# A change to a kernel

A Trainium2 kernel in raw Bass. Each change is traced through the code before it is run; then its result is given, and at the end why.

## The inputs

From the reference program:

~~~python
D_MODEL = 1024
BATCH = 1
SEQ = 512
DEPTH = 1
CHUNK = 64
N_META = 16
PAD = CHUNK - N_META
A_KDIM = 128
A_HEADS = D_MODEL // A_KDIM
A_FDIM = A_HEADS * A_KDIM
A_WIDTH = D_MODEL // 2
A_VDIM = A_WIDTH // A_HEADS
POOL_WINDOWS = (2, 4, 8, 16)
B_GROUPS = 4
B_WIDTH = D_MODEL // 2
B_GDIM = B_WIDTH // B_GROUPS
N_BRANCH = 2
SPLITS = (A_FDIM, 2 * A_FDIM, 2 * A_FDIM + A_WIDTH, 2 * A_FDIM + 2 * A_WIDTH,
          2 * A_FDIM + 2 * A_WIDTH + B_WIDTH, 2 * A_FDIM + 2 * A_WIDTH + B_WIDTH + D_MODEL)
IN_COLS = 2 * A_FDIM + 2 * A_WIDTH + B_WIDTH + N_BRANCH * D_MODEL
D_FF = ((8 * D_MODEL // 3 + 127) // 128) * 128
CONV_W = 3
EPS = 1e-6
BLOCK_Q = 128
RMS_EPS = 1e-6
MLA_HEADS = 16
MLA_Q_RANK = 256
MLA_KV_RANK = 128
MLA_NOPE_DIM = 64
MLA_ROPE_DIM = 32
MLA_V_DIM = 64
MLA_WIDTH = MLA_HEADS * MLA_V_DIM
MLA_SCALE = 1.0 / math.sqrt(MLA_NOPE_DIM + MLA_ROPE_DIM)
ROPE_THETA = 10000.0
FOX_HEADS = 16
FOX_HEAD_DIM = 64
FOX_WIDTH = FOX_HEADS * FOX_HEAD_DIM
def setup_inputs(seed=0):
    out = dict(first_inputs(seed))
    for name, value in second_inputs(seed + 1).items():
        if name != "x":
            out[name + "_2"] = value
    return out
def setup_inputs(seed=0):
    import zlib
    import numpy as np
    out = dict(_drawn_inputs(seed))
    spreads = {}
    factors = {'b_f': 8.0, 'conv_b': 7.901}
    for name, (base, spread) in spreads.items():
        noise = np.random.default_rng([zlib.crc32(name.encode()), seed]).standard_normal(out[name].shape)
        drawn = base * np.exp(spread * noise) if base else spread * noise
        out[name] = __import__('jax').numpy.asarray(drawn.astype(out[name].dtype))
    for name, factor in factors.items():
        out[name] = (out[name] * factor).astype(out[name].dtype)
    return out
~~~

## The kernel

This version passes the check below. Parts that the changes do not touch are left out, as marked.

~~~python
from contextlib import ExitStack
import numpy as np
import concourse.bass as bass
from concourse import mybir
F32 = mybir.dt.float32
F32R = mybir.dt.float32r
BF16 = mybir.dt.bfloat16
U8 = mybir.dt.uint8
ALU = mybir.AluOpType
ACT = mybir.ActivationFunctionType
AX = mybir.AxisListType
P = 128
D = 1024
KT = D // P
NM = 16
SEQ = 512
T = NM + SEQ
HALF = T // 2
# ... lines 19 to 25 left out
PADC = 16
# ... lines 27 to 32 left out
HEADS = 16
ROPE = 32
NOPE = 64
QW = NOPE + ROPE
DV = 64
QB = SEQ // P
MLA_SCALE = 1.0 / float(np.sqrt(QW))
# ... lines 40 to 81 left out
        self.mode, self.slot, self.first, self.last, self.name = mode, slot, first, last, name
# ... lines 83 to 89 left out
        self.slot, self.before = [], []
# ... lines 91 to 93 left out
    def unit(self, parts, kt, cols, own_place=False):
# ... lines 95 to 113 left out
def make_plan():
    pl = Plan()
    n = 0
    def two(names, w, col0, x, kt=KT, mode="full", slots=(0, 1)):
# ... lines 118 to 189 left out
    pl.ukv = pl.unit([("w_ukv_2", i) for i in range(2)], 1, 2048)
    pl.uq = [pl.unit([("w_uq", 8 * i)], 2, 1024) for i in range(2)]
    pl.next_slot = pl.slot[pl.uq[0]]
# ... lines 193 to 217 left out
    for kind, x in order:
# ... lines 219 to 221 left out
        pl.piece((kind, x), unit_of[kind], 128 * (x % 2), KT, "z", "real" if kind == "xq" else "full",
                 slot=1 if kind == "xq" and x < 2 else 0)
# ... lines 224 to 234 left out
def build_program(nc: bass.Bass, a, out):
    pl = make_plan()
    NU = len(pl.units)
    ctx = ExitStack()
    with ctx:
        def at(name, shape, dt, offset):
            size = int(np.prod(shape[1:])) * {F32: 4, F32R: 4, BF16: 2, U8: 1}[dt]
            return nc.alloc_sbuf_tensor_at(name, shape, dt, offset=offset), offset + size
        def sem(name):
            return ctx.enter_context(nc.semaphore(name))
# ... lines 245 to 264 left out
        A = (o + 31) // 32 * 32
        B = A + KT * T * 4
        C = B + 2 * KT * T * 4
# ... lines 268 to 292 left out
        MIXHI = e
# ... lines 294 to 308 left out
        wphi, e2 = at("wphi", [P, 512], F32R, A)
        wpraw, _ = at("wpraw", [P, 512], F32, e2)
        wplo, e2 = at("wplo", [P, 512], F32R, e2)
# ... lines 312 to 319 left out
        oahi, e2 = at("oahi", [P, 4, T], F32R, C + 10240)
        oalo, e2 = at("oalo", [P, 4, T], F32R, e2)
        hT2, _ = at("hT2", [P, KT, T], F32, AVOFF)
        mixhi, e2 = at("mixhi", [P, KT, T], F32R, MIXHI)
        mixlo, e2 = at("mixlo", [P, KT, T], F32R, e2)
# ... lines 325 to 348 left out
        nrb, e = at("nrb", [P, T], F32, N0 + 4 * T * 4)
        assert e <= nc.sbuf_usable_end, e
        htok, e = at("htok", [P, QB, D], F32, C)
        vtok, e = at("vtok", [P, 5, D], F32, e)
# ... lines 353 to 375 stand in the diff
        r1, e2 = at("r1", [P, SEQ], F32, e2)
        assert e2 <= e + 3 * T * 4
# ... lines 378 to 395 left out
        e2 = YOFF + 2 * (1344 + 14 * P) * 4
        fq = [at(f"fq{i}", [P, SEQ], F32, e2 + i * SEQ * 4)[0] for i in range(2)]
        fk, e2 = at("fk", [P, T], F32, e2 + 2 * SEQ * 4)
# ... lines 399 to 403 left out
        PS = ctx.enter_context(nc.psum_tensor("PS", [P, 8, 512], F32))
        el = small[:, 0:8].rearrange("p (h c) -> p h c", h=2)
        lb, omlb, lbe, epst, fbias = small[:, 8:16], small[:, 16:24], small[:, 24:40], small[:, 40:41], small[:, 41:42]
# ... lines 407 to 442 left out
        mixhi_ready, mixz_ready = sem("mixhi_ready"), sem("mixz_ready")
# ... lines 444 to 450 stand in the diff
        fmixhi, fmix = sem("fmixhi"), sem("fmix")
        fin_sq, fin_sum, fin_rstd, fin_out, out_done = sem("fin_sq"), sem("fin_sum"), sem("fin_rstd"), sem("fin_out"), sem("out_done")
        class Norm:
            def __init__(self, name, src, K, n, width, sqb, ztb, rbb, gain, dst, lhs=None):
                self.src, self.K, self.n, self.width = src, K, n, width
# ... lines 456 to 467 left out
        norm1 = Norm("n1", h_src, KT, T, D, None, zt, None, "norm1", zpair)
# ... lines 469 to 479 stand in the diff
        normk = Norm("nk", lambda k: cqT[:, 2, :], 1, T, 128, nsq, nzt, crb[1], "kvn", lambda k: (ckhi[:, :], cklo[:, :]))
        class Attn:
            def __init__(self, name, row, rs):
                self.row, self.rs = row, rs
                self.s_done, self.m_ready = sem(name + "s_done"), sem(name + "m_ready")
# ... lines 485 to 488 left out
                self.e_ready, self.v_moved = sem(name + "e_ready"), sem(name + "v_moved")
        mla, fox = Attn("mla_", rowm, rsm), Attn("fox_", rowf, rsf)
# ... lines 491 to 494 left out
        def acc_real(name, rows=slice(0, P), n=SEQ):
            return PS[rows, BANK[pl.tile[name][0]], 0:n]
# ... lines 497 to 503 left out
        def tile_done(eng, name):
            eng.wait_ge(pe_mark, pl.tile[name][1])
        def tile_free(ins, name):
            ins.then_inc(acc_free[pl.tile[name][0]], 1)
        def tile_freed(eng, name):
            slot, _, uses = pl.tile[name]
            eng.wait_ge(acc_free[slot], uses + 1)
# ... lines 511 to 534 left out
        def U(name, i=0):
            return pl.unit_of[name][i]
# ... lines 537 to 543 left out
        first_of, end_of = {}, {}
        for u, ahead in zip(seq, seq[2:]):
# ... lines 546 to 552 stand in the diff
                     ("pool_scale", 0, "pscale"), ("norm2_g", 0, "norm2"), ("final_norm_g", 0, "final"),
                     ("pre_norm_g_2", 0, "pre"), ("mla_q_norm_g_2", 0, "qn"), ("mla_kv_norm_g_2", 0, "kvn"),
                     ("conv_w", 1, "convw"), ("conv_b", 1, "convb"))
        PRM_DMAS = 16 * (len(ROW_LOADS) - 1)
        def row_load(name, half, dst):
            src = a[name]
# ... lines 559 to 585 left out
        def _(sp):
            sp.dma_start(xm[:, :], a["meta_tokens"]).then_inc(x_in, 16)
            for i in range(QB):
                sp.dma_start(xt[:, i, :], a["x"][0, P * i:P * (i + 1), :]).then_inc(xt_in[i], 16)
            def dram(name):
                t = a[name]
                return t if len(t.shape) == 2 else t.rearrange("l k n -> (l k) n")
            def load(u):
                parts, kt, cols = pl.units[u]
                s = pl.slot[u]
                if pl.before[u] is not None:
# ... lines 597 to 602 stand in the diff
                        dst = raw[s][:, :].rearrange("p (k h c) -> p k h c", k=2, h=8)
                        hs = slice(part[1], part[1] + 8)
                        for k in range(2):
                            for d0, s0, n in ((0, 0, QW), (96, NOPE + 16, 16), (112, NOPE, 16)):
# ... lines 607 to 616 left out
                    if name == "w_pool":
                        src = a["w_pool"][0].rearrange("g c d -> c g d")
                        dst = raw[s][:, 0:512].rearrange("p (g d) -> p g d", g=4)
                    else:
# ... lines 621 to 626 stand in the diff
                if u == 1:
                    for name, half, dst in ROW_LOADS[1:]:
                        sp.dma_start(*row_load(name, half, dst)).then_inc(prm_in, 16)
                if u == 2:
                    sp.dma_start(cstage[:, 0:P], a["c_causal"]).then_inc(const_in, 16)
                    sp.dma_start(cstage[:, P:P + HEADS], a["c_pick"]).then_inc(const_in, 16)
                    sp.dma_start(cstage[:, P + HEADS:], a["c_level"]).then_inc(const_in, 16)
                    sp.dma_start(inv_n[:, :], a["c_inv"]).then_inc(const_in, 16)
                    sp.dma_start(emask[:, :], a["c_ends"]).then_inc(const_in, 16)
# ... lines 636 to 638 left out
                if u == spill_at:
                    sp.wait_ge(norm1.z_ready, KT)
                    sp.dma_start(hspill, hT[:, :, :].rearrange("p k t -> p (k t)")).then_inc(spilled, 16)
# ... lines 642 to 647 left out
        def _(pool):
# ... lines 649 to 666 left out
            pool.wait_ge(pe_mark, pl.tile[("dn", 7)][1])
            nc.gpsimd.dma_start(trig[:, :, :], a["c_trig"]).then_inc(late_in, 16)
# ... lines 669 to 674 stand in the diff
                    if x >= 2:
                        pool.wait_ge(A.o_ready, x // 2)
# ... lines 677 to 680 left out
                for h in range(HEADS + 2):
                    if h >= 2:
                        if h < HEADS:
                            pool.wait_ge(A.g_turned, 4 * (h - 1))
                        spread_row(h - 2)
# ... lines 686 to 691 stand in the diff
                          .then_inc(A.e_ready, 1)
            pool.wait_ge(v_cleared, 1)
            for i in range(1, QB):
                for j in range(2):
# ... lines 696 to 701 stand in the diff
            gather_ends(fox)
            pool.wait_ge(fox.o_done, KT)
            nc.gpsimd.dma_start(gpost[:, :], a["post_norm_g_2"].broadcast_to([P, D])).then_inc(late_in, 16)
        @block.tensor
        def _(pe):
            mm, tr = nc.tensor.matmul, nc.tensor.transpose
            X = {"z": (zhi, zlo), "ob": (obhi, oblo), "oa": (oahi, oalo), "g": (ghi, glo), "cq": (cqhi, cqlo),
# ... lines 709 to 738 left out
            def gemm_steps(name, free=True):
# ... lines 740 to 742 left out
                parts, kt, cols = pl.units[p.unit]
                s = pl.slot[p.unit]
                pe.wait_ge(w_lo, p.unit + 1)
                slot, _, uses = pl.tile[name]
                if p.first and uses and free:
                    pe.wait_ge(acc_free[slot], uses)
                W = [t[:, 0:kt * cols].rearrange("p (k c) -> p k c", k=kt)
                     for t in (hi[s], lo[s])]
                def step(k, terms=((0, 0), (0, 1), (1, 0)), end=(1, 0), banks=(0, 1)):
                    for w, x in terms:
                        first = p.first and k == 0 and w == 0 and x == 0
                        last = p.last and k == p.kt - 1 and (w, x) == end
                        if p.mode == "values":
                            rows = KEYS[p.k0]
                            lhs = (ckhi, cklo)[x][:, P * p.k0:P * p.k0 + rows]
                            rhs = (hi, lo)[w][s][:, D + 512 * p.col:D + 512 * (p.col + 1)]
                            outs = [(PS[0:rows, BANK[slot], :], lhs, rhs)]
                        elif p.mode == "keys":
                            lhs = (hi, lo)[w][s][:, P * p.col:P * (p.col + 1)]
                            outs = [(PS[:, BANK[slot], 0:HALF], lhs,
                                     (ckhi, cklo)[x][:, HALF * p.k0:HALF * (p.k0 + 1)])]
                        elif p.mode == "tokens":
                            lhs = X["mx"][x][:, k, P * p.k0:P * p.k0 + P]
                            outs = [(PS[:, 2 * slot, 0:256], lhs, W[w][:, k, :])]
                        else:
                            lhs = W[w][:, k, p.col:p.col + P]
# ... lines 769 to 780 left out
                            else:
                                t0 = NM if p.mode == "real" and p.x != "g" else 0
# ... lines 783 to 835 left out
            def turn_values(src, j, turned, copied, tile_name, tiles):
# ... lines 837 to 839 left out
                m0, t0 = tiles
# ... lines 841 to 844 left out
            def rec_step(p, i):
                b = 9 * p
                if i == 0:
# ... lines 848 to 851 left out
                    for hh in range(2):
                        for c in range(4):
                            t0, n = chunk(c)
# ... lines 855 to 857 left out
                if 1 <= i <= 7:
# ... lines 859 to 877 left out
                    for hh in range(2):
                        for c in range(1, 5):
                            t0, n = chunk(c)
# ... lines 881 to 899 left out
                    if i <= 4:
                        c = i - 1
                        t0, n = chunk(c)
# ... lines 903 to 913 left out
                if i == 8:
                    pe.wait_ge(s_ready, 4 * p + 4)
                    q, k = qf[p % 2], kf[p % 2]
                    for hh in range(2):
                        mm(PS[0:NM, 6, 64 + 16 * hh:80 + 16 * hh], k[:, hh, 0:NM], q[:, hh, 0:NM], start=True, stop=True)
                        for c in range(1, 5):
                            t0, n = chunk(c)
# ... lines 921 to 929 left out
                for c in range(5):
                    t0, n = chunk(c)
# ... lines 932 to 1011 left out
            for k in range(KT):
                pe.wait_ge(h1_lo, k + 1)
                ends = [step(k) for step in pair_steps]
                if k == 3:
                    pe.wait_ge(fadd, 2 * (KT - 1))
                    mm(PS[:, 6, :], ones[:, :], suma[:, :], start=True, stop=True).then_inc(fsum_done, 1)
                    mm(PS[:, 7, :], ones[:, :], sumb[:, :], start=True, stop=True).then_inc(fsum_done, 1)
# ... lines 1019 to 1025 stand in the diff
            for i in range(5):
                for j in range(2):
# ... lines 1028 to 1031 left out
            def scores(A, h, i):
                if 4 * h + i >= 2:
                    pe.wait_ge(A.m_ready, 4 * h + i - 1)
                if i == 0:
# ... lines 1036 to 1043 stand in the diff
                if i == 3:
                    cuts = [(PS[:, 5, 0:264], 0), (PS[:, 6, 0:264], 264)]
# ... lines 1046 to 1056 stand in the diff
                ins.then_inc(A.s_done, 1)
            def turn(A, h, g):
                if g == 0:
                    if A is fox and h == 0:
                        tile_freed(pe, ("xq", 1))
                    pe.wait_ge(A.p_exp, 4 * h + 4)
                done = A.pt_a if g % 2 == 0 else A.pt_v
                if 2 * h + g // 2:
                    pe.wait_ge(done, 2 * h + g // 2)
# ... lines 1066 to 1068 left out
                if g == 3:
                    pe.wait_ge(A.e_ready, 4 * h + 4)
# ... lines 1071 to 1100 left out
            def attention(A, project, between, at, fill):
                for h in range(HEADS + 2):
                    project(h)
                    if h < HEADS:
                        scores(A, h, 0)
                        scores(A, h, 1)
                    if h >= 3 and h % 2 == 1:
                        weigh(A, h // 2 - 1)
                    elif A is mla and h >= 2:
                        turn_residual(h // 2 - 1)
                    fill(h, 0)
                    for i in range(4):
                        if i == at(h):
                            between(h)
                        if 1 <= h <= HEADS:
                            turn(A, h - 1, i)
                        if h < HEADS and i < 2:
                            scores(A, h, i + 2)
                        fill(h, i + 1)
            def mla_project(h):
                for x in ([0, 1] if h == 0 else [h + 1]):
                    if x < HEADS:
                        gemm(("mq", x), normq.z_ready if x == 0 else None)
                    if x == 0:
                        gemm(("mk", 0, 0))
                        gemm(("mk", 0, 1))
                if h == 0:
                    for n in (("mv", 3, 1), ("mv", 4, 0), ("mv", 4, 1)):
                        tile_freed(pe, n)
# ... lines 1130 to 1136 stand in the diff
            def mla_fill(h, i):
                for x, k in MZ_STEPS.get((h, i), ()):
                    if k == 0:
                        portion[0] = gemm_steps(("mz", x))
# ... lines 1141 to 1146 left out
            pe.wait_ge(mla.pt_a, 2 * HEADS)
            pe.wait_ge(mla.pt_v, 2 * HEADS)
# ... lines 1149 to 1219 left out
        def _(act):
            steps, table = [0], [None]
            def A_(out_, in_, func, **kw):
                if func in (ACT.Silu, ACT.Sigmoid):
                    table[0] = func
                assert func not in (ACT.Exp, ACT.Ln) or table[0] == "log_exp"
                return nc.scalar.activation(out_, in_, func, **kw)
# ... lines 1227 to 1230 left out
            def tick(ins):
                steps[0] += 1
                ins.then_inc(act_step, 1)
# ... lines 1234 to 1236 left out
            def w_high(*units):
                for u in units:
                    assert u == n_high[0], (u, n_high)
                    n_high[0] += 1
                    _, kt, cols = pl.units[u]
                    s_ = pl.slot[u]
                    act.wait_ge(w_landed[s_], landed_at[u])
                    A_(hi[s_][:, 0:kt * cols], raw[s_][:, 0:kt * cols], ACT.Copy).then_inc(w_hi, 1)
# ... lines 1245 to 1343 left out
            for name, hooks in order:
# ... lines 1345 to 1357 left out
                src = acc_full(name) if kind in ("v", "f", "pin") else acc_late(name)
# ... lines 1359 to 1435 left out
            for k in range(KT):
# ... lines 1437 to 1439 left out
                A_(zhi[:, k, NM:T], hT[:, k, NM:T], ACT.Copy, scale=g12[:, k:k + 1]).then_inc(h1_hi, 1)
# ... lines 1441 to 1445 left out
                A_((qb[k % 2] if k else sumb)[:, :], hT[:, k, NM:T], ACT.Square, scale=col("final", k)).then_inc(fsq, 1)
# ... lines 1447 to 1449 left out
                if k == 4:
# ... lines 1451 to 1453 left out
                    A_(rm[:, :], rm[:, :], ACT.Exp, scale=-0.5).then_inc(meta_step, 1)
                if k == 5:
                    act.wait_ge(meta_step, M_Z)
# ... lines 1457 to 1469 stand in the diff
                tile_done(act, n)
                if i == QB:
                    act.wait_ge(v_cleared, 1)
                tile_free(A_(dst, acc_real(n, slice(0, rows)), ACT.Copy), n)
            w_high(pl.ukv)
            tile_freed(act, ("ckv", 0))
            norm_sq(normk, 0)
            norm_rb(normk)
            tile_freed(act, ("cq", 0))
# ... lines 1479 to 1484 stand in the diff
            norm_rb(normq)
            v_out(1, 0)
            v_out(2, 0)
            for k in range(2):
# ... lines 1489 to 1496 stand in the diff
                settle()
                tick(A_(f1, f0, ACT.Abs))
                settle()
                tick(A_(f1, f1, ACT.Exp, scale=-1.0))
                settle()
                A_(f1, f1, ACT.Ln, bias=ones[0:HEADS, 0:1]).then_inc(fl_abs, 1)
            def k_out(x, b):
                n, cols = ("mk", x, b), slice(HALF * b, HALF * (b + 1))
# ... lines 1505 to 1512 stand in the diff
                    project(h)
                    for i in range(4):
                        if h < HEADS:
                            act.wait_ge(A.m_ready, 4 * h + i + 1)
                            s = 4 * (h % 2) + i
                            x = Pm[h % 2][:, ATT_OFF[i]:ATT_OFF[i] + ATT_N[i]]
                            A_(x, x, ACT.Exp, bias=negmax[:, s:s + 1], scale=-1.0,
                               accum_out=rowsum[:, s:s + 1]).then_inc(A.p_exp, 1)
                        if i == 1:
                            if A is mla and h >= 2 and h % 2 == 0:
                                k = h // 2 - 1
                                act.wait_ge(ht_turned, k + 1)
                                A_(htok[:, :, P * k:P * (k + 1)], PS[:, 7, :].rearrange("p (i c) -> p i c", i=QB),
                                   ACT.Copy).then_inc(ht_copied, 1)
                            ahead(h)
                        if 1 <= h <= HEADS and i in (1, 3):
                            x, g = h - 1, i - 1
                            act.wait_ge(A.g_turned, 4 * x + g + 1)
                            if x >= 2:
                                act.wait_ge(A.o_done, x // 2)
                            A_(PT[x % 2][:, G_COL[g]:G_COL[g] + G_N[g]], PS[:, 2, 0:G_N[g]], ACT.Copy)\
                                .then_inc(A.pt_a, 1)
                        if i == 2:
                            after(h)
            def mla_project(h):
# ... lines 1538 to 1554 stand in the diff
                    tile_done(act, (kind, k))
                    if k >= 2:
                        act.wait_ge(ygt, KT * b + k - 1)
                    tile_free(A_(nsq[k % 2][:, 0:SEQ], acc_real((kind, k)), ACT.Silu), (kind, k))
                    act.wait_ge(ygt, KT * b + k + 1)
                    A_(yhi[:, k, :], nzt[k % 2][:, 0:SEQ], ACT.Copy).then_inc(yhi_r, 1)
# ... lines 1561 to 1566 left out
            def mx2_high(k):
                act.wait_ge(mix2_ready, k + 1)
                A_(mx2hi[:, k, :], mix2[:, k, :], ACT.Copy).then_inc(fmixhi, 1)
# ... lines 1570 to 1651 left out
        def _(dve):
            V = nc.vector
            steps = [0]
            def tick(ins):
                steps[0] += 1
                ins.then_inc(dve_step, 1)
# ... lines 1658 to 1660 left out
            def w_low(*units):
                for u in units:
                    assert u == n_low[0], (u, n_low)
                    n_low[0] += 1
                    _, kt, cols = pl.units[u]
                    s_, n_ = pl.slot[u], kt * cols
                    dve.wait_ge(w_hi, u + 1)
                    V.tensor_tensor(lo[s_][:, 0:n_], raw[s_][:, 0:n_], hi[s_][:, 0:n_].bitcast(F32), ALU.subtract)\
                     .then_inc(w_lo, 1)
# ... lines 1670 to 1766 left out
            def rec_step(p, i, part=None):
# ... lines 1768 to 1782 left out
                def sub(x):
# ... lines 1784 to 1793 left out
                    tl, tr_, _, shape = level_views(t, x - 1)
# ... lines 1795 to 1901 left out
            def pool_prep(g, between=lambda: None):
                W_, w = T + PADC, POOL_WINDOWS[g]
                tile_freed(dve, ("pin", g))
                src = pin[:, g, :]
# ... lines 1906 to 1914 left out
                c0 = PADC + w - 1
# ... lines 1916 to 2085 left out
            for j in range(4):
# ... lines 2087 to 2110 left out
                if j == 2:
# ... lines 2112 to 2119 left out
                    V.tensor_tensor(zlo[:, :, 0:NM], zm[:, :, :], zhi[:, :, 0:NM].bitcast(F32), ALU.subtract)\
                     .then_inc(meta_step, 1)
            w_low(U(("cq", 0)))
# ... lines 2123 to 2134 stand in the diff
            def q_latent(k):
                n = ("cq", k)
                tile_done(dve, n)
                tile_free(V.tensor_tensor(cqT[:, k, NM:T], acc_real(n), nrb[:, NM:T], ALU.mult), n)
# ... lines 2139 to 2152 left out
            tile_freed(dve, ("kpe", 0))
            r_ = slice(64, P)
            t1, t2 = PT[0][r_, 0:T], PT[0][r_, T:2 * T]
            for i in range(2):
# ... lines 2157 to 2164 stand in the diff
            norm_split(normk)
            q_latent(1)
            v_out(0, 0)
            w_low(pl.uq[0])
            tile_freed(dve, ("cq", 1))
# ... lines 2170 to 2184 stand in the diff
                            if h >= 2 and i == 0:
                                dve.wait_ge(A.g_turned, 4 * (h - 1))
                            cut = halves if i == 3 else lambda t: t
                            V.tensor_tensor_reduce(out=cut(Pm[h % 2][:, ATT_OFF[i]:ATT_OFF[i] + ATT_N[i]]),
                                                   in0=s_view(i), in1=cut(cmask[:, T - ATT_N[i]:T]), op0=ALU.add,
                                                   op1=ALU.min, scale=1.0, scalar=3.0e38,
                                                   accum_out=negmax[:, s:s + 1]).then_inc(A.m_ready, 1)
                        if i == 1:
                            if 1 <= h <= HEADS:
                                x = h - 1
                                dve.wait_ge(A.p_exp, 4 * x + 4)
                                if x >= 2:
                                    dve.wait_ge(A.g_turned, 4 * (x - 1))
                                s = 4 * (x % 2)
                                V.reciprocal(Pe[x % 2][:, NM::2 * NM], rowsum[:, s:s + 4]).then_inc(A.r_ready, 1)
                            ahead(h)
                            between(h)
                        if i == 3 and h >= 3 and h % 2 == 1:
                            p = h // 2 - 1
                            dve.wait_ge(A.o_done, p + 1)
                            dve.wait_ge(A.r_spread, 128 * (p + 1))
                            V.tensor_tensor(omla[:, p, :], PS[:, 7, :], A.rs[:, :], ALU.mult).then_inc(A.o_ready, 1)
                        if 1 <= h <= HEADS and i >= 2:
                            x, g = h - 1, 2 * i - 3
                            dve.wait_ge(A.g_turned, 4 * x + g + 1)
                            if x >= 2:
                                dve.wait_ge(A.o_done, x // 2)
                            ins = V.tensor_copy(PT[x % 2][:, G_COL[g]:G_COL[g] + G_N[g]], PS[:, 3, 0:G_N[g]])
                            if g == 3:
                                tick(ins)
                                if x >= 2:
                                    dve.wait_ge(A.r_spread, 64 * (x - 1))
                                V.tensor_copy(A.row[x % 2][:, :], PS[:, 3, P:2 * P]).then_inc(A.row_ready, 1)
                                ins = V.tensor_tensor(
                                    PT[x % 2][:, G_END:G_END + 4 * NM].rearrange("p (i c) -> p i c", i=QB),
                                    PS[:, 3, 2 * P - NM:2 * P].unsqueeze(1).broadcast_to([P, QB, NM]),
                                    emask[:, :].rearrange("p (i c) -> p i c", i=QB), ALU.mult)
                            ins.then_inc(A.pt_v, 1)
            def gate_sums(i):
                f0, f1 = fgt[0:HEADS, 0, :], fgt[0:HEADS, 1, :]
                settle()
                if i == 0:
                    dve.wait_ge(fl_abs, 1)
# ... lines 2228 to 2238 left out
                elif i == 6:
                    tick(V.tensor_tensor(nch[32:32 + HEADS, :], f0, nch[0:HEADS, :].bitcast(F32), ALU.subtract))
                elif i == 7:
                    tick(V.tensor_copy(nch[64:P, :], nch[0:64, :].bitcast(F32)))
# ... lines 2243 to 2254 stand in the diff
                                           in1=r1[:, :], op0=ALU.mult, op1=ALU.mult).then_inc(h1_ready, 1)
                    dve.wait_ge(h1_ready, k + 1)
                    V.scalar_tensor_tensor(out=nzt[k % 2][:, NM:T], in0=hT[:, k, NM:T], scalar=col("pre", k),
                                           in1=nrb[:, NM:T], op0=ALU.mult, op1=ALU.mult).then_inc(z2_t, 1)
                elif 2 <= h <= HEADS:
                    k = h // 2 - 1
                    dve.wait_ge(z2_hi, k + 1)
                    V.tensor_tensor(zlo[:, k, NM:T], nzt[k % 2][:, NM:T], zhi[:, k, NM:T].bitcast(F32),
                                    ALU.subtract).then_inc(z2_lo, 1)
# ... lines 2264 to 2267 left out
            def q_out(x):
                n = ("mq", x)
# ... lines 2270 to 2283 stand in the diff
                    tile_freed(dve, (kind, k))
# ... lines 2285 to 2335 left out
            def split_lo(h):
# ... lines 2337 to 2340 left out
                V.tensor_tensor(xqa[i][o, :], q[r, :], xqa[i][r, :].bitcast(F32), ALU.subtract).then_inc(fox_lo, 1)
                V.tensor_copy(xqb[i][o, :], pick[o, h:h + 1].bitcast(F32).broadcast_to([64, SEQ])).then_inc(fox_lo, 1)
                dve.wait_ge(fox_hi, 4 * h + 4)
                V.tensor_tensor(xkb[i][r, :], fk[r, :], xka[i][r, :].bitcast(F32), ALU.subtract).then_inc(fox_lo, 1)
            def fox_project(h):
                if h == 0:
# ... lines 2347 to 2353 stand in the diff
            dve.wait_ge(late_in, 48)
            for j in range(4):
                cols = slice(256 * j, 256 * (j + 1))
                for i in range(QB):
                    n = ("fin", j, i)
                    dve.wait_ge(fin_sq, QB * j + i + 1)
                    if j == 3:
                        V.tensor_reduce(ssum[:, i:i + 1], fsum[:, 4 * i:4 * i + 4], AX.X, ALU.add).then_inc(fin_sum, 1)
# ... lines 2362 to 2364 left out
                    if j == 3:
                        tile_freed(dve, n)
                        dve.wait_ge(fin_rstd, i + 1)
                        for half in store_parts(i):
                            V.scalar_tensor_tensor(out=mtok[:, i, half], in0=mtok[:, i, half], scalar=ssum[:, i:i + 1],
                                                   in1=htok[:, i, half], op0=ALU.mult, op1=ALU.add).then_inc(fin_out, 1)
# ... lines 2371 to 2386 left out
~~~

## The check

Each version is built for the chip and then run in the instruction-level simulator with its race detector on. The run must end, and the outputs must be finite and agree with the reference within bounds. A version can fail by a data race, a semaphore race, a deadlock, NaN or inf, wrong values, a read of memory that it has not written, or a refusal by the build. The simulator fills memory that was never written with NaN and refuses most reads of bytes that still belong to an earlier tile. The race detector takes semaphore waits and drains, with what follows from them, as order. Queue order serves between TensorE's matmuls and transposes, except in the row-tile case below; on another engine it does not order a compute instruction's write after an earlier compute instruction's read, whatever the distance. It also counts as data races, when nothing orders them, two engines on one PSUM bank and 32-partition quadrant, reads included; two matmuls from different row tiles of one tiling mode into one bank and quadrant; and two Pool instructions in which different Q7 cores both read or both write the same 16 partitions, the cores being counted from each operand's start partition. A wait on an engine's compute instruction covers its earlier compute instructions. Most reads of SBUF or PSUM bytes last written under another tensor's name are refused, padding included.

## Change 1, to the kernel above

~~~diff
--- before.py
+++ after.py
@@ -353,23 +353,31 @@
         YOFF = e
         crb = [at(f"crb{i}", [P, T], F32, e + i * T * 4)[0] for i in range(2)]
         kps, _ = at("kps", [P, T], F32, e + 10752 + 2 * T * 4)
-        r1l, e2 = at("r1l", [P, SEQ], F32, e + 17920)
+        r1l, e2 = at("r1l", [P, SEQ], F32, e + 17408)
         r2t, e2 = at("r2t", [P, SEQ], F32, e2)
         r2s, e2 = at("r2s", [P, SEQ], F32, e2)
         Pm = [at(f"Pm{i}", [P, 1344], F32, e + i * 1344 * 4)[0] for i in range(2)]
         e += 2 * 1344 * 4
-        PT = [at(f"PT{i}", [P, 14 * P], F32, e + i * 14 * P * 4)[0] for i in range(2)]
-        Pe = [at(f"Pe{i}", [P, P], F32, e + (i + 1) * 14 * P * 4 - P * 4)[0] for i in range(2)]
+        PT = [at(f"PT{i}", [P, 1344], F32, e + i * 1344 * 4)[0] for i in range(2)]
+        Pe = [at(f"Pe{i}", [P, P], F32, e + (26 + i) * P * 4)[0] for i in range(2)]
         e += 2 * 14 * P * 4
         cqhi, e = at("cqhi", [P, 2, T], F32R, e)
         cqlo, e = at("cqlo", [P, 2, T], F32R, e)
         ckhi, e = at("ckhi", [P, T], F32R, e)
         cklo, e = at("cklo", [P, T], F32R, e)
-        qh = [at(f"qh{i}", [P, SEQ], F32, e + i * SEQ * 4)[0] for i in range(2)]
+        qhi = [at(f"qhi{i}", [P, SEQ], F32R, e + i * SEQ * 4)[0] for i in range(2)]
         e += 2 * SEQ * 4
-        kh = [at(f"kh{i}", [P, T], F32, e + i * T * 4)[0] for i in range(2)]
+        khi = [at(f"khi{i}", [P, T], F32R, e + i * T * 4)[0] for i in range(2)]
         e += 2 * T * 4
-        kh += [at(f"kh{2 + i}", [P, T], F32, e + (1 + i) * T * 4)[0] for i in range(2)]
+        khi += [at(f"khi{2 + i}", [P, T], F32R, e + (1 + i) * T * 4)[0] for i in range(2)]
+        lo_of, hi_of = (lambda u: 16512 + pl.slot[u] * 16384), (lambda u: 16512 + pl.slot[u] * 16384 + 8192)
+        qsum = [at(f"qsum{i}", [P, SEQ], F32, hi_of(pl.ukv) + 4 * D + i * SEQ * 4)[0] for i in range(2)]
+        qlo = [at(f"qlo{i}", [P, SEQ], F32R, hi_of(pl.ukv) + 4 * D + i * SEQ * 4)[0] for i in range(2)]
+        klo_a = [at("kloa0", [P, T], F32R, lo_of(pl.ukv) + 4 * D)[0], at("kloa1", [P, T], F32R, YOFF + 21504)[0]]
+        klo_b = [at(f"klob{i}", [P, T], F32R, at_(pl.uq[0]))[0] for i, at_ in enumerate((lo_of, hi_of))]
+        klo_c = [at(f"kloc{i}", [P, T], F32R, at_(pl.uq[1]))[0] for i, at_ in enumerate((lo_of, hi_of))]
+        klo = [*klo_a, *klo_c, *klo_a, *klo_b, *klo_a, *klo_b, *klo_a, *klo_c]
+        K_SUM, K_HIGH, K_LOW, K_SECOND, K_FOURTH, K_LAST = 1, 3, 5, 9, 11, 13
         trig, e = at("trig", [P, 3, T], F32, e)
         rowm = [at(f"rowm{i}", [P, P], F32, e + i * P * 4)[0] for i in range(2)]
         rsm, e2 = at("rsm", [P, SEQ], F32, e + 4 * P * 4)
@@ -444,7 +452,8 @@
         c_ready, silu_ready, ghi_ready, g_ready = sem("c_ready"), sem("silu_ready"), sem("ghi_ready"), sem("g_ready")
         h1_ready, meta_turned, h1_meta = sem("h1_ready"), sem("meta_turned"), sem("h1_meta")
         ht_turned, ht_copied = sem("ht_turned"), sem("ht_copied")
-        fl_abs, kr_ready = sem("fl_abs"), sem("kr_ready")
+        fl_abs, kr_step = sem("fl_abs"), sem("kr_step")
+        q_hi, q_lo, k_hi = sem("q_hi"), sem("q_lo"), sem("k_hi")
         fox_hi, fox_lo = sem("fox_hi"), sem("fox_lo")
         xv_turned, xv_copied = sem("xv_turned"), sem("xv_copied")
         ygt, yhi_r, y_ready = sem("ygt"), sem("yhi_r"), sem("y_ready")
@@ -469,11 +478,10 @@
         norm2 = Norm("n2", h_src, KT, T, D, nsq, nzt, nrb, "norm2", zpair)
         fsq, fadd, fsum_done, meta_step = sem("fsq"), sem("fadd"), sem("fsum_done"), sem("meta_step")
         M_SQUARED, M_SPREAD, M_SUMMED, M_ROOT, M_Z, M_HIGH, M_LOW = range(1, 8)
-        r1sq, r2in, r2log, r1_log, r1_ready, rz_ready = (sem("r1sq"), sem("r2in"), sem("r2log"), sem("r1_log"),
-                                                          sem("r1_ready"), sem("rz_ready"))
+        r2in, roots_step = sem("r2in"), sem("roots_step")
+        R1_LOG, R1_SQUARE, R2_LOG, RZ_READY, R2_READY, R1_READY = range(1, 7)
         h1_hi, h1_lo = sem("h1_hi"), sem("h1_lo")
         v_cleared, e_cleared = sem("v_cleared"), sem("e_cleared")
-        r2_ready = sem("r2_ready")
         z2_t, z2_hi, z2_lo = sem("z2_t"), sem("z2_hi"), sem("z2_lo")
         normq = Norm("nq", lambda k: cqT[:, k, :], 2, T, 256, nsq, nzt, crb[0], "qn",
                      lambda k: (cqhi[:, k, :], cqlo[:, k, :]))
@@ -546,7 +554,7 @@
             more = (ahead, pl.pool_unit) if ahead == U(("og", 0)) else (ahead,)
             first_of[by_unit[u][0]] = more
             end_of[by_unit[u][-1]] = more
-        MZ_AT = {2: (pl.uq[1],), 10: (U(("mz", 0)),), 15: (U(("mz", 2)),), 16: (U(("mz", 4)),)}
+        MZ_AT = {5: (pl.uq[1],), 13: (U(("mz", 0)),), 16: (U(("mz", 2)),), 17: (U(("mz", 4)),)}
         XU_AT = {1: (U(("xk", 2)),), 3: (U(("xq", 4)),), 5: (U(("xk", 4)),), 7: (U(("xq", 6)),), 9: (U(("xk", 6)),),
                  11: (U(("xz", 0)),), 13: (U(("xz", 2)),), 15: (U(("xz", 4)),)}
         ROW_LOADS = (("norm1_g", 0, "norm1"), ("lb_logits", 0, "lb0"), ("b_f", 0, "bf"), ("head_norm_g", 0, "head"),
@@ -597,6 +605,8 @@
                     sp.wait_ge(pe_mark, pl.unit_end[pl.before[u]])
                 if u == pl.pool_unit:
                     sp.wait_ge(spilled, 16)
+                if u in SCORES_READ:
+                    sp.wait_ge(mla.s_done, 4 * SCORES_READ[u])
                 for part in parts:
                     if part[0] == "w_uq":
                         src = a["w_uq_2"][0].rearrange("(k p) (h c) -> p k h c", p=P, c=QW)
@@ -621,6 +631,7 @@
                         src = dram(name)[row0:row0 + kt * P, col0:col0 + n].rearrange("(k p) c -> p k c", p=P)
                         dst = raw[s][:, 0:kt * cols].rearrange("p (k c) -> p k c", k=kt)[:, :, d0:d0 + n]
                     sp.dma_start(dst, src).then_inc(w_landed[s], 16)
+            SCORES_READ = {pl.uq[1]: 4, U(("mz", 0)): 12, U(("mz", 2)): HEADS}
             spill_at = 3
             for u in range(NU):
                 load(u)
@@ -669,6 +680,23 @@
             def move_ends(A):
                 for i in range(QB - 1):
                     nc.gpsimd.dma_start(vtok[32 * i:32 * i + NM, QB, :], vtok[0:NM, i + 1, :]).then_inc(A.v_moved, 16)
+            def rope_rows(h):
+                done = {0: K_LOW, 3: K_SECOND, 11: K_FOURTH}[h]
+                pool.wait_ge(mla.e_ready, 4 * h + 3)
+                pool.wait_ge(q_lo, h + 2)
+                pairs = [(dst, klo_a[1]) for dst in (klo_b if h == 3 else klo_c)]
+                if h == 0:
+                    pool.wait_ge(kr_step, K_LOW)
+                    pairs = [(khi[2], khi[0]), (khi[3], khi[0])] + pairs
+                else:
+                    tile_done(pool, ("mq", h + 1))
+                for n, (dst, src) in enumerate(pairs):
+                    nc.gpsimd.tensor_copy(dst[64:P, :], src[64:P, :]).then_inc(kr_step, 1)
+                    pool.wait_ge(kr_step, done + n + 1)
+            def query_low(x):
+                pool.wait_ge(q_hi, x + 1)
+                nc.gpsimd.tensor_tensor(qlo[x % 2][:, :], qsum[x % 2][:, :], qhi[x % 2][:, :].bitcast(F32), ALU.subtract)\
+                  .then_inc(q_lo, 1)
             def gather_ends(A):
                 def spread_row(x):
                     pool.wait_ge(A.row_ready, x + 1)
@@ -686,6 +714,10 @@
                     if h >= HEADS:
                         continue
                     for i in range(QB):
+                        if A is mla and i == 2 and h + 1 < HEADS:
+                            query_low(h + 1)
+                        if A is mla and i == 3 and h in (0, 3, 11):
+                            rope_rows(h)
                         pool.wait_ge(A.p_exp, 4 * h + i + 1)
                         o_ = ATT_OFF[i] + P * (i + 1)
                         nc.gpsimd.tensor_copy(Pe[h % 2][:, 32 * i:32 * i + NM], Pm[h % 2][:, o_:o_ + NM])\
@@ -696,6 +728,7 @@
                     tile_freed(pool, ("mv", i, j))
             move_ends(mla)
             pool.wait_ge(e_cleared, 2)
+            query_low(0)
             gather_ends(mla)
             pool.wait_ge(xv_copied, 2 * KT)
             move_ends(fox)
@@ -1019,7 +1052,7 @@
             for ins in ends:
                 ins.then_inc(pe_mark, 1)
             gemm(("cq", 0))
-            pe.wait_ge(r1_log, 1)
+            pe.wait_ge(roots_step, R1_LOG)
             pe.wait_ge(r2in, 1)
             stats(normk, ones)
             gemm(("cq", 1))
@@ -1036,8 +1069,13 @@
                     if A is mla:
                         for b in range(2):
                             tile_freed(pe, ("mk", h // 2, b))
+                        pe.wait_ge(q_lo, h + 1)
                         if h == 2:
-                            pe.wait_ge(kr_ready, 2)
+                            pe.wait_ge(kr_step, K_SECOND)
+                        elif h == 6:
+                            pe.wait_ge(kr_step, K_FOURTH)
+                        elif h == 14:
+                            pe.wait_ge(kr_step, K_LAST)
                     else:
                         pe.wait_ge(fox_lo, 3 * (h + 1))
                 t0, n = P * i, ATT_N[i]
@@ -1046,11 +1084,14 @@
                 else:
                     bank = 4 if i % 2 == 0 else 5
                     cuts = [(PS[:, bank, 0:n], 0)]
+                if A is mla:
+                    for x, (lhs, rhs) in enumerate(((qhi[h % 2], khi[h % 4]), (qhi[h % 2], klo[h]), (qlo[h % 2], khi[h % 4]))):
+                        for dst, c0 in cuts:
+                            c1 = c0 + dst.shape[-1]
+                            ins = mm(dst, lhs[:, t0:t0 + P], rhs[:, c0:c1], start=x == 0, stop=x == 2)
                 for dst, c0 in cuts:
                     c1 = c0 + dst.shape[-1]
-                    if A is mla:
-                        ins = mm(dst, qh[h % 2][:, t0:t0 + P], kh[h % 4][:, c0:c1], start=True, stop=True)
-                    else:
+                    if A is fox:
                         i_ = h % 2
                         mm(dst, xqa[i_][:, t0:t0 + P], xka[i_][:, c0:c1], start=True, stop=False)
                         ins = mm(dst, xqb[i_][:, t0:t0 + P], xkb[i_][:, c0:c1], start=False, stop=True)
@@ -1130,7 +1171,7 @@
             def mla_between(h):
                 if h < HEADS - 2:
                     gemm(("mk", h // 2 + 1, h % 2))
-            pe.wait_ge(kr_ready, 1)
+            pe.wait_ge(kr_step, K_LOW)
             MZ_STEPS = {(15, 0): ((0, 0), (0, 1)), (15, 1): ((0, 2),), (15, 2): ((0, 3),), (15, 4): ((0, 4), (0, 5)),
                         (16, 0): ((0, 6),), (16, 1): ((0, 7), (1, 0)), (16, 2): ((1, 1), (1, 2)),
                         (16, 3): ((1, 3), (1, 4)), (16, 4): ((1, 5), (1, 6), (1, 7))}
@@ -1457,13 +1498,13 @@
                     A_(zhi[:, :, 0:NM], zm[:, :, :], ACT.Copy).then_inc(meta_step, 1)
             w_high(U(("cq", 0)))
             act.wait_ge(fsum_done, 1)
-            A_(r1l[:, :], PS[:, 6, :], ACT.Ln, scale=1.0 / D, bias=epst).then_inc(r1_log, 1)
-            act.wait_ge(r1_log, 1)
-            A_(r2t[:, :], r1l[:, :], ACT.Exp, scale=-1.0).then_inc(r1sq, 1)
+            A_(r1l[:, :], PS[:, 6, :], ACT.Ln, scale=1.0 / D, bias=epst).then_inc(roots_step, 1)
+            act.wait_ge(roots_step, R1_LOG)
+            A_(r2t[:, :], r1l[:, :], ACT.Exp, scale=-1.0).then_inc(roots_step, 1)
             act.wait_ge(r2in, 1)
-            A_(r2t[:, :], r2t[:, :], ACT.Ln, scale=1.0 / D, bias=epst).then_inc(r2log, 1)
+            A_(r2t[:, :], r2t[:, :], ACT.Ln, scale=1.0 / D, bias=epst).then_inc(roots_step, 1)
             act.wait_ge(r2in, 2)
-            A_(nrb[:, NM:T], r2s[:, :], ACT.Exp, scale=-0.5).then_inc(rz_ready, 1)
+            A_(nrb[:, NM:T], r2s[:, :], ACT.Exp, scale=-0.5).then_inc(roots_step, 1)
             def v_out(i, j):
                 n, rows = ("mv", i, j), KEYS[i]
                 dst = vtok[0:P, i, SEQ * j:SEQ * (j + 1)] if i < QB else vtok[96:96 + NM, i, SEQ * j:SEQ * (j + 1)]
@@ -1479,6 +1520,9 @@
             norm_sq(normq, 0)
             norm_hi(normk, 0)
             w_high(pl.uq[0])
+            act.wait_ge(kr_step, K_SUM)
+            for i in range(2):
+                A_(khi[i][64:P, :], PT[0][64:P, 0:T], ACT.Copy).then_inc(kr_step, 1)
             tile_freed(act, ("cq", 1))
             norm_sq(normq, 1)
             v_out(0, 1)
@@ -1489,8 +1533,8 @@
                 norm_hi(normq, k)
             v_out(3, 0)
             v_out(4, 0)
-            A_(nrb[:, NM:T], r2t[:, :], ACT.Exp, scale=-0.5).then_inc(r2_ready, 1)
-            A_(r1[:, :], r1l[:, :], ACT.Exp, scale=-0.5).then_inc(r1_ready, 1)
+            A_(nrb[:, NM:T], r2t[:, :], ACT.Exp, scale=-0.5).then_inc(roots_step, 1)
+            A_(r1[:, :], r1l[:, :], ACT.Exp, scale=-0.5).then_inc(roots_step, 1)
             f0, f1 = fgt[0:HEADS, 0, :], fgt[0:HEADS, 1, :]
             tick(A_(f0, kps[0:HEADS, :], ACT.Identity, bias=fbias[0:HEADS, :]))
             def forget_log():
@@ -1505,8 +1549,12 @@
                 tile_done(act, n)
                 if x >= 2:
                     act.wait_ge(mla.s_done, 8 * (x - 1))
-                tick(A_(kh[2 * x % 4][0:NOPE, cols], acc_real(n, slice(0, NOPE), HALF), ACT.Copy))
-                tile_free(A_(kh[2 * x % 4 + 1][0:NOPE, cols], acc_real(n, slice(NOPE, P), HALF), ACT.Copy), n)
+                for r in range(2):
+                    A_(khi[2 * x % 4 + r][0:NOPE, cols], acc_real(n, slice(NOPE * r, NOPE * (r + 1)), HALF), ACT.Copy)\
+                        .then_inc(k_hi, 1)
+            def q_high(x):
+                tile_freed(act, ("mq", x))
+                A_(qhi[x % 2][:, :], qsum[x % 2][:, :], ACT.Copy).then_inc(q_hi, 1)
             def attention(A, project, ahead, after):
                 log_exp()
                 for h in range(HEADS + 2):
@@ -1538,17 +1586,21 @@
                 if h == 0:
                     k_out(0, 0)
                     k_out(0, 1)
+                    q_high(0)
                 if h == 1:
                     forget_log()
                 if h < HEADS and h % 2 == 1:
                     k = h // 2
                     act.wait_ge(z2_t, k + 1)
                     A_(zhi[:, k, NM:T], nzt[k % 2][:, NM:T], ACT.Copy).then_inc(z2_hi, 1)
-                w_high(*MZ_AT.get(h, ()))
+                if h != 16:
+                    w_high(*MZ_AT.get(h, ()))
             def mla_after(h):
+                if h == 16:
+                    w_high(*MZ_AT[h])
                 if h < HEADS - 2:
                     k_out(h // 2 + 1, h % 2)
-            attention(mla, mla_project, lambda h: None, mla_after)
+            attention(mla, mla_project, lambda h: q_high(h + 1) if h < HEADS - 1 else None, mla_after)
             def gated(kind, A, b):
                 act.wait_ge(A.o_done, KT)
                 for k in range(KT):
@@ -2123,12 +2175,12 @@
             tick(V.memset(nrb[:, 0:NM], 1.0))
             tick(V.memset(cmask[:, 0:T - P], 0.0))
             dve.wait_ge(fsum_done, 2)
-            dve.wait_ge(r1sq, 1)
+            dve.wait_ge(roots_step, R1_SQUARE)
             V.tensor_tensor(r2t[:, :], PS[:, 7, :], r2t[:, :], ALU.mult).then_inc(r2in, 1)
-            dve.wait_ge(r2log, 1)
+            dve.wait_ge(roots_step, R2_LOG)
             V.tensor_tensor(r2s[:, :], r2t[:, :], r1l[:, :], ALU.add).then_inc(r2in, 1)
             settle()
-            dve.wait_ge(rz_ready, 1)
+            dve.wait_ge(roots_step, RZ_READY)
             def scaled(dst, name):
                 tile_done(dve, name)
                 tile_free(V.tensor_tensor(halves(dst), acc_full(name), halves(nrb[:, :]), ALU.mult), name)
@@ -2157,8 +2209,7 @@
                 for t_, rows, x in ((t1, slice(32, 64), 1), (t2, slice(64, 96), 2)):
                     tick(V.tensor_tensor(t_[32 * i:32 * i + 32, :], kps[rows, :], trig[rows, x, :], ALU.mult))
             settle()
-            tick(V.tensor_tensor(kh[0][r_, :], t1, t2, ALU.add))
-            V.tensor_tensor(kh[1][r_, :], t1, t2, ALU.add).then_inc(kr_ready, 1)
+            V.tensor_tensor(t1, t1, t2, ALU.add).then_inc(kr_step, 1)
             w_low(pl.ukv)
             q_latent(0)
             tile_freed(dve, ("ckv", 0))
@@ -2170,15 +2221,20 @@
             v_out(1, 1)
             norm_zt(normq, 0)
             norm_zt(normq, 1)
+            dve.wait_ge(kr_step, K_HIGH)
+            V.tensor_tensor(klo_a[1][r_, :], t1, khi[1][r_, :].bitcast(F32), ALU.subtract).then_inc(kr_step, 1)
             v_out(2, 1)
             norm_lo(normq, 0)
             norm_lo(normq, 1)
             v_out(3, 1)
             v_out(4, 1)
-            def attention(A, project, between, ahead):
+            V.tensor_tensor(klo_a[0][r_, :], t1, khi[0][r_, :].bitcast(F32), ALU.subtract).then_inc(kr_step, 1)
+            def attention(A, project, between, ahead, after):
                 for h in range(HEADS + 2):
                     project(h)
                     for i in range(4):
+                        if i == 3:
+                            after(h)
                         if h < HEADS:
                             dve.wait_ge(A.s_done, 4 * h + i + 1)
                             s = 4 * (h % 2) + i
@@ -2243,12 +2299,11 @@
             def mla_project(h):
                 if h == 0:
                     q_out(0)
-                    tick(V.tensor_copy(kh[2][r_, :], kh[0][r_, :]))
-                    V.tensor_copy(kh[3][r_, :], kh[1][r_, :]).then_inc(kr_ready, 1)
+                    k_low(0, 0)
+                    k_low(0, 1)
                     q_out(1)
                 if h == 1:
-                    dve.wait_ge(r1_ready, 1)
-                    dve.wait_ge(r2_ready, 1)
+                    dve.wait_ge(roots_step, R1_READY)
                 if h % 2 == 1 and h < HEADS:
                     k = h // 2
                     V.scalar_tensor_tensor(out=hT[:, k, NM:T], in0=hT[:, k, NM:T], scalar=col("final", k),
@@ -2270,14 +2325,29 @@
                 tile_done(dve, n)
                 if x >= 2:
                     dve.wait_ge(mla.s_done, 4 * (x - 1))
-                tile_free(V.scalar_tensor_tensor(out=qh[x % 2][:, :], in0=acc_real(n), scalar=-MLA_SCALE,
+                tile_free(V.scalar_tensor_tensor(out=qsum[x % 2][:, :], in0=acc_real(n), scalar=-MLA_SCALE,
                                                  in1=trig[:, 0, NM:T], op0=ALU.mult, op1=ALU.mult), n)
+            def k_low(x, b):
+                n, cols = ("mk", x, b), slice(HALF * b, HALF * (b + 1))
+                dve.wait_ge(k_hi, 4 * x + 2 * b + 2)
+                if x >= 2:
+                    dve.wait_ge(mla.s_done, 8 * (x - 1))
+                for r in range(2):
+                    ins = V.tensor_tensor(klo[2 * x + r][0:NOPE, cols], acc_real(n, slice(NOPE * r, NOPE * (r + 1)), HALF),
+                                          khi[2 * x % 4 + r][0:NOPE, cols].bitcast(F32), ALU.subtract)
+                    if r == 0:
+                        tick(ins)
+                tile_free(ins, n)
+            def mla_after(h):
+                if h < HEADS - 2:
+                    k_low(h // 2 + 1, h % 2)
             def mla_ahead(h):
                 if h >= 2:
                     gate_sums(h - 2)
                 if h < HEADS:
                     w_low(*MZ_AT.get(h - 1, ()))
-            attention(mla, mla_project, lambda h: None, mla_ahead)
+            attention(mla, mla_project, lambda h: None, mla_ahead, mla_after)
+            w_low(*MZ_AT[HEADS + 1])
             def gated(kind, A, b):
                 for k in range(KT):
                     dve.wait_ge(A.o_ready, k + 1)
@@ -2347,7 +2417,7 @@
                     split_lo(0)
                     w_low(U(("xq", 2)))
             attention(fox, fox_project, lambda h: split_lo(h + 1) if h < HEADS - 1 else None,
-                      lambda h: w_low(*XU_AT.get(h, ())))
+                      lambda h: w_low(*XU_AT.get(h, ())), lambda h: None)
             gated("xz", fox, 1)
             dve.wait_ge(y_ready, 2 * KT)
             gates(1)
~~~

### Trace

1. The hunks in order.
- Layout: `r1l` moves to YOFF+17408, `PT` shrinks to 1344 columns, and `Pe` moves. `qhi`/`khi` replace `qh`/`kh`. `qsum`, `qlo`, `klo_a/b/c` are placed in the weight `hi`/`lo` slots.
- Semaphores: `kr_step`, `q_hi`, `q_lo`, `k_hi` and `roots_step` replace seven older ones.
- `MZ_AT` moves; SP loads gain `SCORES_READ`.
- Pool gains `rope_rows` and `query_low`.
- PE scores become three F32R terms with new waits.
- ACT writes `khi` and `qhi`, and `k_out` no longer frees its tile.
- DVE writes `klo` and `qsum`, `k_low` frees the tile, and an `after` hook runs at `i == 3`.

2. Bytes from YOFF. `Pm` takes 0..10752, `PT[0]` 10752..16128, `PT[1]` 16128..21504. `kloa1` takes 21504..23616. `Pe` takes 24064..24576 and 24576..25088, which is exactly where `e` lands. `kps` takes 14976..17088, `r1l` 17408..19456, `r2t` up to 21504, `r2s` 21504..23552. `r2s` shares bytes with `kloa1`, but DVE waits `RZ_READY`, the ACT read of `r2s`, before writing `kloa1`. The transposed scores need 128·(4+3+2+1)+64 = 1344 columns; `G_COL` and `G_END` are left out, and this count agrees with the new size.

3. Is `PT[0]` overwritten while `t1` or `kps` is still needed? `t1` is columns 0..527 and `t2` ends at 14976, where `kps` begins. The last `t1` read is the `klo_a[0]` subtraction, before DVE attention. ACT's first `PT[0]` write at h=1 follows DVE's `m_ready`. DVE's write follows `p_exp`, later on ACT than the `kps` read. ACT's own `kps` read comes before the settles in `forget_log` at h=1. All are ordered.

4. `roots_step`: ACT alone increments it, in the order 1 log, 2 square, 3 second log, 4 rz, 5 r2, 6 r1. Each wait names the matching count, and `R1_READY` = 6 covers both final roots.

5. `kr_step`: DVE's sum gives 1; ACT waits 1 and adds two, giving 3; DVE waits 3 and adds two, giving 5. Pool waits 5, then adds four copies (9), two at h=3 (11) and two at h=11 (13). Each stage starts after the previous count, so no wait can be met by another mix. PE waits 5, then 9 at head 2, 11 at head 6 and 13 at head 14.

6. Does `klo_b` destroy `uq[0]` weights in use? `klob` covers columns 0..527; head x uses columns 128x in k=0, so heads 0 to 4 are touched. `rope_rows(3)` waits `tile_done(pool, ("mq", 4))`, exactly the last of those. Heads 5 to 7 start at column 640. At h=11 the same holds for heads 8 to 12 in `uq[1]`. `k_low(3, b)` waits on mk tiles issued after mq 4. The match is exact.

7. Does `klo` reuse overrun a reader? The list puts heads 0,1,4,5,8,9,12,13 in a, 2,3,14,15 in c, and 6,7,10,11 in b. `k_low(x)` waits `s_done` 8(x-1): x=2 needs 8, x=5 needs 32 for heads 6 and 7, x=6 needs 40. All are met. `uq[1]` loads after 16 scores (heads 0..3), mz0 after 48 (heads 0..11), mz2 after 64. The mz4 conversion is at ACT h=17, after `m_ready` 64. The slot map is left out; these bounds fit three slots.

8. The upper half of ukv: values read `hi`/`lo` from column D, keys read columns below D. `klo_a[0]` is written after `v_out(4, 1)`. `qsum[0]` is written after mq 0, on PE behind the value tiles. Both `qsum` buffers fill 4096 bytes, and `kloa0` needs 2112.

9. The query chain. `q_out(x)` waits `s_done` 4(x-1), so head x-2 has read `qlo[x%2]` and `qhi[x%2]`. ACT then reads `qsum`, raises `q_hi`; Pool subtracts in place and raises `q_lo`; PE waits `q_lo` h+1. The bytes read as `qsum` were last written as `qsum`, and those read as `qlo` as `qlo`.

10. PSUM of the mk tiles: ACT copies both halves, with `k_hi` reaching 4x+2b+2. DVE waits for that count, subtracts and frees the tile on its second instruction, so ACT and DVE never share the bank unordered and PE rewrites only after both. The Trainium skill's PSUM page counts reads against reads as collisions; this wait is what separates them.

11. Is there a cycle? At h, PE runs mq h+1 first, then DVE's `q_out(h+1)`, ACT's `q_high(h+1)` at i=1 and Pool's `query_low(h+1)` at i=2; PE needs it only at h+1. `k_low` at DVE i=3 needs `k_out` at ACT i=2, which needs `m_ready` 4h+3, already issued at DVE i=2. Pool at h needs `turn` of h-2, complete in PE loop h-1. No cycle appears.

12. Pool cores. The `rope_rows` copies start at partition 64, the others at 0. The GPSIMD page of the Trainium skill says consecutive Pool instructions are no barrier between cores. The copies stand behind `e_ready` 4h+3 and `q_lo` h+2, both its own counts, and each is waited before the next.

13. Score terms: start at x=0, stop at x=2, on banks 4, 5 or 5 and 6; the two cuts at i=3 lie in different banks, so no start clears another group. `khi[2]`, `khi[3]` lie over `trig` planes 1 and 2, read only before the sum; plane 0 stays for `q_out`. PSUM and SBUF operands of `k_low` are legal for DVE.

14. `rope_rows` copies F32R to F32R without the `bitcast(F32)` used on other printed reads. The Trainium skill does not say that this is refused. `w_low` for mz2, now at key 16, rests on a left-out line: the old keys 15 and 16 were also not reached by `if h < HEADS`, so a hidden caller for h-1 at h=16 and 17 fits, and the added last line serves 17.

15. No fault follows from the printed lines. The riskiest new access is the Pool write of `klo_b` over live `uq[0]` weights, closed by `tile_done(pool, ("mq", h + 1))`. The forecast is a pass, with residual doubt on hidden layout lines and the F32R copy.

Verdict before the run: it passes the check (chance of passing: 75 in 100).

### Result

The version passed the check. It also gave the right result on a Trainium2 chip.

## Why change 1 passed

A near version failed with a data race:

~~~text
RaceCondition: Serialization hazard (Pool instruction with Q7 core 4 reading SBUF partitions 64-79 then Pool instruction with Q7 core 0 reading SBUF partitions 64-79): the earlier instruction is Pool instruction #24 and engine Pool is only synchronized with Pool instructions through #20 when the current instruction issues; two Q7 cores both reading, or both writing, the same 16 SBUF partitions at the same time can corrupt data and hang the Pool engine (seen on trn2 hardware). Make the Pool engine wait for the earlier instruction's completion before it issues the current one.
Earlier instruction:
[cut]
~~~

From that version to this one:

~~~diff
--- before.py
+++ after.py
@@ -682,4 +682,7 @@
                     nc.gpsimd.dma_start(vtok[32 * i:32 * i + NM, QB, :], vtok[0:NM, i + 1, :]).then_inc(A.v_moved, 16)
             def rope_rows(h):
+                done = {0: K_LOW, 3: K_SECOND, 11: K_FOURTH}[h]
+                pool.wait_ge(mla.e_ready, 4 * h + 3)
+                pool.wait_ge(q_lo, h + 2)
                 pairs = [(dst, klo_a[1]) for dst in (klo_b if h == 3 else klo_c)]
                 if h == 0:
@@ -688,6 +691,7 @@
                 else:
                     tile_done(pool, ("mq", h + 1))
-                for dst, src in pairs:
+                for n, (dst, src) in enumerate(pairs):
                     nc.gpsimd.tensor_copy(dst[64:P, :], src[64:P, :]).then_inc(kr_step, 1)
+                    pool.wait_ge(kr_step, done + n + 1)
             def query_low(x):
                 pool.wait_ge(q_hi, x + 1)
~~~

The place that the repair changes is Pool's `rope_rows`. Its copies use `dst[64:P, :]` and `src[64:P, :]`, so by the cores counted from the start partition, core 0 serves 64-79. The neighbouring `query_low` subtraction and `Pe` copies start at 0, where core 4 serves 64-79. The rule comes from the check and the message: two Pool instructions in which different Q7 cores both read or both write the same 16 partitions must be ordered by a wait or an explicit drain.

The passing version waits on both sides. At h=0 the earlier Pool work is `query_low(0)`, the copies for i=0 and 1, `query_low(1)` and the copy for i=2. `pool.wait_ge(mla.e_ready, 4 * h + 3)` needs 3 and `pool.wait_ge(q_lo, h + 2)` needs 2, so all of it is complete. After each copy, `pool.wait_ge(kr_step, done + n + 1)` waits for 6 to 9 at h=0, 10 and 11 at h=3, 12 and 13 at h=11. The last of these also holds back the next start-0 `Pe` copy.

The near version lacked these lines. Its message names core 4 then core 0 reading 64-79, with Pool synchronized only through #20 when #24 was the earlier instruction. That is likely a start-0 `Pe` copy or `query_low`, then the first rope copy; the message is cut.

The trace in hindsight. Step 12 decided it: it set the start-64 copies against the start-0 ones and closed them with `e_ready` 4h+3, `q_lo` h+2 and the wait after each copy. The near version's race, core 4 then core 0, shows that a wait before the first copy is needed; the waits after the copies came in the same repair and were not tried apart. Step 1 is wrong in one detail: `kloa1` lies at YOFF+21504, as step 2 has it, and not in a weight slot. Step 15 ranked the `klo_b` write as riskiest, while the observed failure of the near version lay in step 12's place.

Step 14's doubts are settled for this build: the F32R copy was accepted and the run completed correctly. Its account of the `w_low` for mz2 rests on a left-out caller, step 7 on the left-out slot map, and step 2's use of 1344 columns on the left-out `G_COL` and `G_END`.

To carry over. When a change adds Pool instructions starting at another partition than their Pool neighbours, check for a wait on Pool's own completed work both before the first and after the last.
